# A change to a kernel

A Trainium2 kernel in raw Bass. Each change is traced through the code before it is run; then its result is given, and at the end why.

## The inputs

From the reference program:

~~~python
D_MODEL = 1024
BATCH = 1
SEQ = 256
DEPTH = 1
D_MIX = 512
N_BRANCH = 3
GLA_HEADS = 4
GLA_DK = 64
GLA_DV = 128
GLA_RANK = 16
GLA_TAU = 16.0
GLA_CHUNK = 64
POOL_WINDOWS = (2, 4, 8, 16)
POOL_GROUPS = 4
POOL_GC = D_MIX // POOL_GROUPS
MOBA_HEADS = 8
MOBA_DH = D_MIX // MOBA_HEADS
MOBA_BLOCK = 256
MOBA_TOPK = 3
MOBA_QBLOCK = 128
D_FF = -(-8 * D_MODEL // (3 * 256)) * 256
EPS = 1e-6
NEG = -1e30
IN_SIZES = (GLA_HEADS * GLA_DK, GLA_HEADS * GLA_DK, GLA_HEADS * GLA_DV, GLA_RANK,
            GLA_HEADS * GLA_DV, D_MIX, D_MIX, D_MIX, D_MIX, N_BRANCH * D_MODEL)
D_IN = sum(IN_SIZES)
D_FF_2 = 2816
HEAD_DIM = 64
NSA_HEADS = 8
NSA_KV_GROUPS = 2
NSA_HPG = NSA_HEADS // NSA_KV_GROUPS
CMP_BLOCK = 32
CMP_STRIDE = 16
CMP_HIDDEN = 256
SEL_BLOCK = 64
SEL_TOP_N = 16
SEL_Q_BLOCK = 64
WINDOW = 512
WIN_Q_BLOCK = 128
FOX_HEADS = 8
FOX_Q_BLOCK = 128
MEM_LEN = 256
MEM_HEADS = 4
MEM_HEAD_DIM = D_MODEL // MEM_HEADS
NUM_BUCKETS = 32
MAX_DISTANCE = 128
RMS_EPS = 1e-6
def setup_inputs(seed=0):
    out = dict(first_inputs(seed))
    for name, value in second_inputs(seed + 1).items():
        if name != "x":
            out[name + "_2"] = value
    return out
def setup_inputs(seed=0):
    import zlib
    import numpy as np
    out = dict(_drawn_inputs(seed))
    spreads = {}
    factors = {'gla_b_g': 2.933,
     'ffn1_norm_2': 8.0,
     'mix_norm_2': 8.0,
     'cmp_pos_k_2': 8.0,
     'cmp_pos_v_2': 3.42,
     'mem_q_norm_2': 8.0,
     'mem_kv_norm_2': 8.0,
     'ffn2_norm_2': 23.991,
     'final_norm_2': 8.378}
    for name, (base, spread) in spreads.items():
        noise = np.random.default_rng([zlib.crc32(name.encode()), seed]).standard_normal(out[name].shape)
        drawn = base * np.exp(spread * noise) if base else spread * noise
        out[name] = __import__('jax').numpy.asarray(drawn.astype(out[name].dtype))
    for name, factor in factors.items():
        out[name] = (out[name] * factor).astype(out[name].dtype)
    return out
~~~

## The kernel

This version passes the check below. Parts that the changes do not touch are left out, as marked.

~~~python
import itertools
from contextlib import ExitStack
import numpy as np
import concourse.bass as bass
from concourse import mybir
F32 = mybir.dt.float32
F32R = mybir.dt.float32r
U8 = mybir.dt.uint8
ALU = mybir.AluOpType
ACT = mybir.ActivationFunctionType
AX = mybir.AxisListType.X
NEG = -1e30
EPS = 1e-6
T = 256
D = 1024
# ... lines 16 to 23 left out
    return np.concatenate([np.arange(a, b) for a, b in spans])
def weight_chunks():
# ... lines 26 to 44 left out
    def memory(n):
# ... lines 46 to 72 left out
    units, chunks, at, held = [], {}, 0, []
# ... lines 74 to 88 left out
MASKS = [1, 2, 4, 8, 16, 32, 64]
C_ID, C_CM, C_INV, C_ROW, C_RST = 0, 128, 512, 576, 577
C_ALL = 577 + 256
def constants():
    f = np.float32
    c = np.zeros((128, C_ALL), f)
# ... lines 95 to 101 stand in the diff
    c[:, C_RST:C_RST + 256] = (np.arange(256) % 64 != 0)
    t = np.arange(128)
    s = t[:, None]
    masks = [(s // (2 * m) == t // (2 * m)) & (s % (2 * m) < m) & (t % (2 * m) >= m) for m in MASKS]
    masks = np.stack(masks + [s == t], 1).astype(np.uint8).reshape(128, 8 * 128)
    slope = (2.0 ** (-8.0 * (np.arange(8) + 1) / 8)).astype(f)
    parts = []
    for qb in range(2):
# ... lines 110 to 112 left out
        parts.append(np.where(k <= tq, b, NEG).astype(f).reshape(128, -1))
    alibi = np.concatenate(parts, 1)
    hot = np.zeros((33, 512), f)
    dist = 255 - np.arange(512)
    n = np.maximum(dist, 0)
    large = 16 + (np.log(np.maximum(n, 1).astype(f) / f(16)) / f(np.log(8.0)) * f(16)).astype(np.int32)
# ... lines 119 to 128 stand in the diff
    COLS[_n] = (sum(w for _, w in COLS.values()), _w)
N_COLS = sum(w for _, w in COLS.values())
class Signal:
    counting = True
    def __init__(self, sem):
        self.sem, self.n, self.value = sem, 0, {}
    def did(self, *key):
        self.n += 1
        if Signal.counting:
            self.value[key] = self.n
        assert self.value[key] == self.n, (self.sem.name, key)
        return self.sem, 1
    def at(self, *key):
        return self.sem, self.value.get(key, 0) if Signal.counting else self.value[key]
# ... lines 143 to 145 left out
    def at(self):
        return self.sem, 16 * self.times
class Line:
    def __init__(self, e):
        self.e, self.seen = e, {}
    def wait_ge(self, sem, value):
        if self.seen.get(sem.name, 0) < value:
            self.seen[sem.name] = value
            self.e.wait_ge(sem, value)
# ... lines 155 to 160 left out
class Banks:
    def __init__(self, tiles, full, out):
        self.tiles, self.sem_full, self.sem_out, self.where = tiles, full, out, {}
# ... lines 164 to 166 left out
    def take(self, ring, *key):
        first, n = (0, 4) if ring == "big" else (4, 4)
# ... lines 169 to 171 left out
        self.where[key] = (b, self.uses[b])
# ... lines 173 to 181 left out
    def filled(self, *key):
        return self.sem_full[self.where[key][0]], 1
    def out(self, *key):
        b, n = self.where.get(key, (4, 0))
        return self.sem_out[b], n
    def emptied(self, *key):
        return self.sem_out[self.where.get(key, (4, 0))[0]], 1
class Split:
    def __init__(self, hi, lo, first, ready, second=None):
        self.hi, self.lo, self.first, self.ready, self.second = hi, lo, first, ready, second
    def of(self, f, n):
        hi, lo, first = self.second if self.second and f >= 4 else (self.hi, self.lo, self.first)
# ... lines 194 to 205 left out
for _n in range(4):
    PRODUCTS[f"gg{_n}"] = ("a", "n3")
for _n in range(2):
    for _name, _of in (("br0", "gla"), ("br1", "pool"), ("br2", "yc"), ("wo", "mixed"), ("up1", "ofox"), ("up0", "onsa"),
                       ("mo", "y"), ("co", "co"), ("f0dn", "f0"), ("f1dn", "f1"), ("f2dn", "f2")):
        PRODUCTS[f"{_name}{_n}"] = ("a", _of)
for _n in range(11):
# ... lines 213 to 219 stand in the diff
for _i in (3, 5, 6):
    STEPS[f"first{_i}"], STEPS[f"second{_i}"] = 2, 3 if _i == 5 else 4
for _i in range(3):
    for _n in range(11):
        STEPS[f"turn{_i}_{_n}"] = 3
THEN = {"fox": ("sel", 0), "sel": ("win", 2)}
def order(chunks, n_units):
    left, split = {}, [0]
# ... lines 228 to 246 left out
    def do(name):
        yield "do", name, 0, 0
# ... lines 249 to 300 left out
    moba = False
    for n in range(6):
        yield from product(f"gt{n}")
        if not moba and "gla" not in left:
            spawn("pool")
            spawn("moba")
            moba = True
# ... lines 308 to 327 left out
    for c in range(11):
        yield from product(f"f1gu{c}", {0: {2: lambda: do("put_by")}, 3: {1: lambda: do("mixer2")}}.get(c, {}))
        spawn(f"turn1_{c}")
        if c == 4:
            spawn("rel")
    yield from product("f1dn0", {10: drain})
# ... lines 334 to 340 stand in the diff
    spawn("gf_tokens")
    spawn("decay")
    for name in ("vf", "kf"):
        yield from product(name)
    spawn("fox")
# ... lines 346 to 351 left out
    yield from drain("fox")
# ... lines 353 to 355 left out
    yield from drain("cmp", "sel", "win")
# ... lines 357 to 376 left out
def build(nc, io):
    with ExitStack() as ctx:
# ... lines 379 to 385 left out
            def new(self, name, shape, dt=F32, off=None):
                size = (int(np.prod(shape[1:])) * (1 if dt == U8 else 4) + 31) // 32 * 32
                o = self.off if off is None else off
                if off is None:
                    self.off += size
                assert max(self.off, o + size) <= limit, (name, self.off - limit)
                return nc.alloc_sbuf_tensor_at(self.tag + name, shape, dt, offset=o)
# ... lines 393 to 403 left out
        cst = fix.new("cst", [128, C_ALL])
# ... lines 405 to 451 left out
        alibi = m1.new("alibi", [128, 8 * 384], off=r2 + 16384)
# ... lines 453 to 466 left out
        xrow = ff.new("xrow", [128, 2, 512], off=late)
        assert ff.off <= late
        m2 = Region("m2_", arena)
# ... lines 470 to 476 stand in the diff
        PT2 = m2.new("PT", [128, 16, 128])
        w1_off = m2.off
        w1 = [m2.new(f"w1{i}", [128, 16, 256], off=w1_off + 16384 * i) for i in range(2)]
        y2 = m2.new("y", [128, 2, D])
        P0 = m2.new("P0", [128, 8, 128], off=m2.off)
        ytmp = m2.new("ytmp", [128, 2, 512])
        PcT = m2.new("PcT", [128, 8, 128])
        gg = m2.new("gg", [128, 2, 2048])
        u_hi, u_lo = m2.new("u_hi", [128, 8, T], F32R), m2.new("u_lo", [128, 8, T], F32R)
        P0f, PT0f = (m2.new(n, [128, 8, 128], off=u.manual_sbuf_range[0]) for n, u in (("P0f", u_hi), ("PT0f", u_lo)))
# ... lines 487 to 492 stand in the diff
        w2v = m2.new("w2v", [128, 2, 64])
        gel = [m2.new(f"gel{i}", [128, 2, 30], off=whi[1][i].manual_sbuf_range[1]) for i in range(2)]
        Pc = m2.new("Pc", [128, 2, 8, 16], off=m2.off)
# ... lines 496 to 503 left out
        fx = m2.new("fx", [128, 3, 256], off=onsa.manual_sbuf_range[0])
        quarter = [m2.new(f"quarter{i}", [128, 256], off=onsa.manual_sbuf_range[0] + 3072 * (1 - i)) for i in range(2)]
        folding = m2.new("folding", [128, 32], off=whi[1][2].manual_sbuf_range[1])
        hot = m2.new("hot", [128, 512], off=onsa.manual_sbuf_range[0])
# ... lines 508 to 513 stand in the diff
        oT_hi = cm.new("oT_hi", [128, 8, T], F32R)
        oT_lo = cm.new("oT_lo", [128, 8, T], F32R)
        cm.off += 8192
        cqT = cm.new("cqT", [128, 8, T])
# ... lines 518 to 528 left out
        def bcast(ap, n):
            return bass.AP(tensor=ap.tensor, offset=ap.offset, ap=[[0, 128], [1, n]])
# ... lines 531 to 533 left out
        ps = Banks(banks, [sem(f"bank{i}_full") for i in range(8)], [sem(f"bank{i}_out") for i in range(8)])
# ... lines 535 to 537 left out
        def signal(name):
            signals.append(Signal(sem(name)))
            return signals[-1]
# ... lines 541 to 545 left out
        gated = signal("gates_mixed")
        silu, hid_v, hid_h, hid_l = (signal(n) for n in ("ffn_silu", "ffn_product", "ffn_upper", "ffn_lower"))
        rms_v = signal("rms_product")
        gla_a, gla_v = signal("gla_activations"), signal("gla_elementwise")
        pool_g, pool_v = signal("pool_windows"), signal("pool_difference")
# ... lines 551 to 563 stand in the diff
        units, chunks, _ = unit_plan()
        plan = list(order(chunks, len(units)))
        ends = {name: chunks[name][-1] for name in chunks}
        loaded = {u: PRODUCTS[name][0] != "a" for name in chunks for u in chunks[name]}
        def slot(ws, u):
            return ws[loaded[u]][u % NSPL]
        class Norm:
# ... lines 571 to 574 left out
            def wide(self, p=128, n=2):
# ... lines 576 to 619 left out
        def score_pairs(name, qb):
            lower, upper = ((0, 2, 4, 6), (1, 3, 5, 7)) if name in ("moba", "fox") else ((0, 1, 2, 3), (4, 5, 6, 7))
            if qb == 0:
                return [((0, lower), (1, upper))]
            return [((0, lower[:2]), (1, upper[:2])), ((2, lower[2:]), (3, upper[2:]))]
# ... lines 625 to 630 left out
        PB2 = {"moba": ((P01, Pb1), (PT01, PT1)), "fox": ((P0f, Pb2), (PT0f, PT2)), "sel": ((P0, Pb2), (PcT, PT2)), "win": ((P0, Pb2), (PcT, PT2))}
        FEATURES = {"moba": "yc", "fox": "ofox", "win": "onsa"}
        def stat_of(name, what, qb):
# ... lines 634 to 641 stand in the diff
            going = {}
            for what, name, j, u in plan:
                if what == "split":
                    if split:
                        split(u)
                elif what == "unit":
                    if unit:
                        unit(name, j, u)
                elif what == "end":
                    if name in (end or {}):
                        end[name]()
                elif what == "do":
                    if name in (do or {}):
                        do[name]()
                elif name in (tasks or {}):
                    if name not in going:
                        going[name] = tasks[name]()
                    next(going[name], None)
            for name, task in going.items():
                assert next(task, "over") == "over", name
        def tensor(q):
            e = q.e
            ps.restart()
            def unit(name, j, u):
# ... lines 666 to 676 left out
                first, last = j == 0, j == len(ids) - 1
                if u < NFIRST:
                    for k in range(kt):
                        q.wait_ge(*xs.ready(k0 + k))
                        q.wait_ge(*w_lo.at(u, k))
                        for f in range(n // 128):
                            o = out[f // 2][:, 256 * (f % 2):256 * (f % 2) + 256]
                            c = slice(128 * f, 128 * f + 128)
                            e.matmul(o, hi[:, k, c], xs.h(k0 + k), start=first and k == 0 and f % 2 == 0, stop=False,
                                     skip_group_check=True)
                            e.matmul(o, lo[:, k, c], xs.h(k0 + k), start=False, stop=False, skip_group_check=True)
                            r = e.matmul(o, hi[:, k, c], xs.l(k0 + k), start=False, stop=last and k == kt - 1,
                                         skip_group_check=True)
                    r.then_inc(*used.did(u))
                    return
                for k in range(kt):
                    q.wait_ge(*xs.ready(k0 + k))
# ... lines 694 to 705 left out
                elif kind == "b":
                    for f in range(n // 128):
                        o = out[f // 2][:, 256 * (f % 2):256 * (f % 2) + 256]
                        c = slice(128 * f, 128 * f + 128)
                        for k in range(kt):
                            e.matmul(o, hi[:, k, c], xs.h(k0 + k), start=first and k == 0 and f % 2 == 0, stop=False,
                                     skip_group_check=True)
                            e.matmul(o, lo[:, k, c], xs.h(k0 + k), start=False, stop=False, skip_group_check=True)
                            r = e.matmul(o, hi[:, k, c], xs.l(k0 + k), start=False, stop=last and k == kt - 1,
                                         skip_group_check=True)
# ... lines 716 to 761 left out
            def rest(i):
                for _ in range(gaps(i)):
                    yield
                across(i)
            def gla():
# ... lines 767 to 776 left out
                for pr in range(2):
                    for _ in range(4):
                        yield
                    for pair in range(4):
                        ss = [ps.take("small", "gla_level", 2 * pr + par, pair) for par in range(2)]
                        for par in range(2):
                            q.wait_ge(*ps.empty("gla_level", 2 * pr + par, pair))
                        q.wait_ge(*gla_v.at("scaled", pr, pair // 2))
                        for i in range(4):
                            lv, w = 2 * pair + i // 2, slice(128 * (i % 2), 128 * (i % 2) + 128)
                            for par in range(2):
                                pa = slice(64 * par, 64 * par + 64)
# ... lines 789 to 791 left out
                                if i == 3:
                                    r.then_inc(*ps.filled("gla_level", 2 * pr + par, pair))
                        if pair < 3:
                            yield
                    for par in range(2):
                        pa, h = slice(64 * par, 64 * par + 64), 2 * pr + par
# ... lines 798 to 821 left out
            def pool():
                for _ in range(4):
                    yield
                for g in range(0, 4, 2):
                    s = ps.take("small", "x", "pool", g // 2)
                    q.wait_ge(*ps.empty("x", "pool", g // 2))
                    q.wait_ge(*land["wpl"].at())
                    q.wait_ge(*pool_g.at("edges"))
                    q.wait_ge(*pool_v.at(3))
# ... lines 831 to 837 stand in the diff
                    q.wait_ge(*ps.empty(name, "scores", qb, g))
# ... lines 839 to 857 stand in the diff
                    for i, (h, k) in enumerate(blocks(qb)[b:b + 4]):
                        r = e.transpose(s[:, 128 * i:128 * i + 128], Ps[qb][:, h, 128 * k:128 * k + 128], ident)
                    r.then_inc(*ps.filled(name, "turned", qb, b))
                def values(qb):
# ... lines 862 to 865 left out
                    q.wait_ge(*values_ready)
                    for f in range(4):
                        for k in range(qb + 1):
                            for half_ in range(2):
                                h = 2 * f + half_
                                r = e.matmul(s[64 * half_:64 * half_ + 64, 128 * f:128 * f + 128], value(h, k),
                                             PTs[qb][:, h * (qb + 1) + k, :], start=f == 0 and k == 0, stop=k == qb,
                                             skip_group_check=True, tile_position=(0, 64 * half_))
# ... lines 874 to 899 left out
            def moba():
                for _ in range(3):
                    yield
                def score(o, h, qb, L):
                    pa = slice(64 * (h % 2), 64 * (h % 2) + 64)
                    return e.matmul(o, mq[pa, h // 2, 128 * qb:128 * qb + 128], mk[pa, h // 2, 0:L], start=True, stop=True)
                yield from together("moba", score, lambda h, k: mv[:, k, 64 * h:64 * h + 64],
                                     [ps.out("mq", 1), ps.out("mk", 1)], ps.out("mv", 1))
# ... lines 908 to 920 stand in the diff
                    q.wait_ge(*ps.empty("cmp1", i))
                    q.wait_ge(*land[f"w1{i}"].at())
                    q.wait_ge(*kv_v.at("rows", i))
# ... lines 924 to 960 left out
                ss = [ps.take("small", "cmp", "scores", i) for i in range(2)]
# ... lines 962 to 964 left out
                q.wait_ge(*ps.out("qn", 1))
                for ti in range(4):
                    for qb, n in enumerate((7, 15)):
                        for g in range(2):
                            pa = slice(64 * g, 64 * g + 64)
# ... lines 970 to 1000 left out
            def selected(w, name):
                def score(o, h, qb, L):
                    pa, ti = tile_of(h)
# ... lines 1004 to 1007 left out
            def rel_bias():
# ... lines 1009 to 1018 left out
                q.wait_ge(*land["hot"].at())
                q.wait_ge(*land["tbl"].at())
                q.wait_ge(*tbl_v.at("masked"))
                e.matmul(s[0:8, :], tbl[0:33, :], hot[0:33, :], start=True, stop=True).then_inc(*ps.filled("table"))
                for _ in range(6):
                    yield
            def memory():
# ... lines 1026 to 1038 left out
            def mem_head(h):
                s = ps.take("small", "mem", "scores", h)
                q.wait_ge(*ps.empty("mem", "scores", h))
# ... lines 1042 to 1047 left out
                r.then_inc(*ps.filled("mem", "scores", h))
# ... lines 1049 to 1051 left out
                q.wait_ge(*ps.empty("mem", "turned", h))
                q.wait_ge(*normed.at("mem", h))
                for i in range(4):
                    r = e.transpose(s[:, 128 * i:128 * i + 128], cP[:, i // 2, h, 128 * (i % 2):128 * (i % 2) + 128], ident)
                r.then_inc(*ps.filled("mem", "turned", h))
# ... lines 1057 to 1059 left out
                q.wait_ge(*ps.out("mem", "turned", h))
# ... lines 1061 to 1067 left out
            def first(i):
# ... lines 1069 to 1088 left out
            def new(i, n):
                for t in range(2):
                    q.wait_ge(*x_at(i, n, t))
                half(i, n)
            run(q, unit=unit,
                do={"begin": begin,
                    **{f"new{i}_{n}": lambda i=i, n=n: new(i, n) for i in (1, 2) for n in range(2)}},
                tasks={"gla": gla, "pool": pool, "moba": moba, "fox": fox, "cmp": cmp, "sel": lambda: selected(0, "sel"),
# ... lines 1097 to 1104 left out
        def scalar(q):
            e = q.e
            def split(u):
# ... lines 1108 to 1165 left out
            def out_rms(i, name, n):
                ss = small("all", 4, "rms", i, "ss")
# ... lines 1168 to 1228 left out
            def decay():
                bf = cols[0:8, COLS["mix_b_forget_2"][0]:COLS["mix_b_forget_2"][0] + 1]
                for i in range(2):
                    q.wait_ge(*land[f"rel{i}"].at())
                q.wait_ge(*ps.out("gf", 0))
                e.activation(fx[0:8, 0, :], gfT[0:8, :], ACT.Abs, bias=bf).then_inc(*fox_a.did("abs"))
                q.wait_ge(*fox_a.at("abs"))
                q.wait_ge(*fox_v.at("min"))
                e.activation(fx[0:8, 0, :], fx[0:8, 0, :], ACT.Exp, scale=-1.0).then_inc(*fox_a.did("exp"))
                q.wait_ge(*fox_a.at("exp"))
                e.activation(fx[0:8, 0, :], fx[0:8, 0, :], ACT.Ln, bias=1.0).then_inc(*fox_a.did("ln"))
            def together(name):
                Ps, PTs = PB2[name]
                def softmax_of(qb, heads, *key):
                    nm, total = stat_of(name, "minus", qb), stat_of(name, "sums", qb)
                    q.wait_ge(*peak.at(name, *key))
                    for h in heads:
                        P = Ps[qb][:, h, 0:128 * (qb + 1)]
                        r = e.activation(P, P, ACT.Exp, bias=nm[:, h:h + 1], accum_out=total[:, h:h + 1])
                    r.then_inc(*expd.did(name, *key))
                def copied(qb, b):
                    q.wait_ge(*ps.full(name, "turned", qb, b))
                    e.activation(PTs[qb][:, b:b + 4, :], ps.tile(name, "turned", qb, b)[:, :].rearrange("p (i t) -> p i t", i=4),
                                 ACT.Copy).then_inc(*ps.emptied(name, "turned", qb, b))
                def upper_of(qb):
                    if name in FEATURES:
                        w = slice(128 * qb, 128 * qb + 128)
                        if name == "win":
                            src = onsa[:, :, w]
                            q.wait_ge(*ps.out("win", "values", qb))
                        else:
                            src = ps.tile(name, "values", qb)[:, :].rearrange("p (f t) -> p f t", f=4)
                            q.wait_ge(*ps.full(name, "values", qb))
                        hi, _ = parts[FEATURES[name]].of(0, 4)
                        e.activation(hi[:, :, w], src, ACT.Copy).then_inc(*x_hi.did(FEATURES[name], qb))
                yield
                softmax_of(0, range(8), 0)
                yield
                softmax_of(1, score_heads(name, 0), 1, 0)
                yield
                softmax_of(1, score_heads(name, 1), 1, 1)
                yield
                if name == "moba":
                    yield
                copied(0, 0)
                yield
                yield
                upper_of(0)
                copied(1, 0)
                yield
                copied(1, 8)
                yield
                yield
                upper_of(1)
# ... lines 1283 to 1321 left out
                s, mx, total = ps.tile("mem", "scores", h), small("m2", 2, "mem", "peak", h), small("m2", 2, "mem", "sums", h)
# ... lines 1323 to 1330 left out
                e.activation(cPT[:, h, :, :], ps.tile("mem", "turned", h)[:, :].rearrange("p (i t) -> p i t", i=4),
                             ACT.Copy).then_inc(*ps.emptied("mem", "turned", h))
# ... lines 1333 to 1347 left out
            def new(i, n):
                half(i, n)
                if n:
                    for n in range(2):
                        for t in range(2):
                            q.wait_ge(*x_at(i, n, t))
                        squares(i, n)
# ... lines 1355 to 1396 left out
            run(q, split=split, end=ended,
# ... lines 1398 to 1401 left out
                tasks={"gla": gla, "pool": pool, "moba": moba, "fox": lambda: together("fox"), "decay": once(decay), "cmp": cmp, "sel": lambda: together("sel"), "win": lambda: together("win"), "memory": memory,
# ... lines 1403 to 1407 left out
        def vector(q):
            e = q.e
            def split(u):
# ... lines 1411 to 1456 left out
            def rest(i):
                root_sum(i)
                for _ in range(before_root(i)):
                    yield
                rstd(norms[i].r, 2, "all", i)
                diagonal(i)
                for _ in range(gaps(i) - before_root(i)):
                    yield
                across(i)
# ... lines 1466 to 1514 left out
            def sum_of(i):
                ss, s2, r = (small("all", n, "rms", i, w) for n, w in ((4, "ss"), (2, "s2"), (2, "r")))
# ... lines 1517 to 1541 left out
            def turn(i, c):
# ... lines 1543 to 1549 left out
                e.tensor_tensor(hid_lo[:, 2 * c:2 * c + 2, :], h, hid_hi[:, 2 * c:2 * c + 2, :].bitcast(F32),
                                ALU.subtract).then_inc(*hid_l.did(i, c))
            def gla():
# ... lines 1553 to 1563 left out
                e.tensor_tensor(lmn[:, :, :], lmn[:, :, :], lab[:, :, :], ALU.subtract).then_inc(*gla_v.did("logs"))
                q.wait_ge(*gla_v.at("logs"))
                q.wait_ge(*land["cst"].at())
# ... lines 1567 to 1590 left out
                e.tensor_tensor(lE[:, 7, :, 0:64], two.to_broadcast([128, 2, 64]), b[:, :, 0:64],
                                ALU.subtract).then_inc(*gla_v.did("levels"))
                for _ in range(2):
                    yield
                for pr in range(2):
                    q.wait_ge(*gla_a.at("decay", pr))
# ... lines 1597 to 1611 left out
                    for pair in range(4):
                        for i in range(2):
                            for h in range(2 * pr, 2 * pr + 2):
                                if i:
                                    q.wait_ge(*gla_v.at("level", h, 2 * pair))
                                elif pair:
                                    q.wait_ge(*ps.out("gla_level", h, pair - 1))
                                q.wait_ge(*ps.full("gla_level", h, pair))
                                e.copy_predicated(
                                    acc[:, 0:2, h, :], msk[:, 2 * pair + i, :].unsqueeze(1).to_broadcast([128, 2, 128]),
                                    ps.tile("gla_level", h, pair)[:, 256 * i:256 * i + 256].rearrange("p (j t) -> p j t", j=2)
                                    ).then_inc(*(ps.emptied("gla_level", h, pair) if i else gla_v.did("level", h, 2 * pair)))
# ... lines 1624 to 1628 left out
                for j in range(2):
# ... lines 1630 to 1633 left out
                    q.wait_ge(*root.at("gla", j))
# ... lines 1635 to 1641 left out
            def pool():
                yield
                q.wait_ge(*pool_g.at("windows"))
                for g in range(4):
                    e.scalar_tensor_tensor(out=pp[:, g, :], in0=(t1, t2)[g % 2][:, g, 16:272], scalar=1.0 / (2 << g),
                                           in1=pu[:, g, 16:272], op0=ALU.mult, op1=ALU.subtract).then_inc(*pool_v.did(g))
# ... lines 1648 to 1652 left out
            def moba():
                for _ in range(3):
                    yield
                yield from together("moba", [land["alibi"].at(), ps.full("x", "gla", 1)])
            def decay():
                bf = cols[0:8, COLS["mix_b_forget_2"][0]:COLS["mix_b_forget_2"][0] + 1]
                q.wait_ge(*fox_a.at("abs"))
# ... lines 1660 to 1673 stand in the diff
                    L = 128 * (qb + 1)
                    mx, nm = stat_of(name, "peak", qb), stat_of(name, "minus", qb)
                    for g, heads in score_pairs(name, qb)[n]:
# ... lines 1677 to 1689 left out
                def normalise(qb, n, part, *key):
# ... lines 1691 to 1709 left out
                    e.tensor_tensor(P, P, by.unsqueeze(by.ndim).to_broadcast(list(P.shape)), ALU.mult).then_inc(*normed.did(name, *key))
# ... lines 1711 to 1714 left out
                def result(qb):
# ... lines 1716 to 1718 left out
                    if name in ("sel", "win"):
                        q.wait_ge(*(ps.out("sel", "values", qb) if name == "win" else ps.out("cmp", "values", qb)))
# ... lines 1721 to 1723 left out
                def lower_of(qb, src, signal_, first_):
# ... lines 1725 to 1729 left out
                    e.tensor_tensor(lo[:, :, w], src, hi[:, :, w].bitcast(F32), ALU.subtract).then_inc(*signal_)
# ... lines 1731 to 1763 left out
            def cmp():
# ... lines 1765 to 1775 left out
                for g in range(2):
                    pa = slice(64 * g, 64 * g + 64)
# ... lines 1778 to 1780 left out
                for i in range(2):
                    q.wait_ge(*land[f"rel{i}"].at())
                for qb, n in enumerate((7, 15)):
                    o, L = (0, 128) if qb == 0 else (1024, 256)
# ... lines 1785 to 1787 left out
                        s = ps.tile("cmp", "scores", i)[:, 64 * qb:64 * qb + 64].rearrange("p (h c) -> p h c", h=4)[:, :, 0:n]
# ... lines 1789 to 1797 left out
                    e.tensor_tensor(P, P, spread(mx, n), ALU.subtract).then_inc(*peak.did("cmp", qb))
                yield
                for qb, n in enumerate((7, 15)):
# ... lines 1801 to 1808 left out
                    if qb == 0:
                        q.wait_ge(*nsa_v.at("gate", "cmp", 0))
                        q.wait_ge(*land["cst"].at())
                        e.tensor_scalar(cc, cc, cst[:, C_ROW:C_ROW + 1], None, ALU.mult).then_inc(*nsa_v.did("first rows"))
                    q.wait_ge(*(nsa_v.at("gate", "cmp", 1) if qb else nsa_v.at("first rows")))
                    P = Pc[:, qb, :, 0:n]
                    e.tensor_tensor(P, P, spread(cc, n), ALU.mult).then_inc(*normed.did("cmp", qb))
# ... lines 1816 to 1819 left out
                                      ps.tile("cmp", "turned", qb, i)[0:n, :].rearrange("p (h t) -> p h t", h=4)
# ... lines 1821 to 1824 left out
                                  ps.tile("cmp", "values", qb)[:, :].rearrange("p (f t) -> p f t", f=4)
# ... lines 1826 to 1836 left out
            def rel_bias():
# ... lines 1838 to 1846 left out
            def memory():
# ... lines 1848 to 1862 left out
            def rows_of(i, swapped):
# ... lines 1864 to 1868 left out
                for g in range(2):
                    half_ = 1 - g if swapped else g
                    pa = slice(64 * half_, 64 * half_ + 64)
# ... lines 1872 to 1881 left out
            def mem_head(h):
                mx, total, rec = (small("m2", 2, "mem", w, h) for w in ("peak", "sums", "inverse"))
                q.wait_ge(*ps.full("mem", "scores", h))
                e.tensor_reduce(mx, ps.tile("mem", "scores", h)[:, :].rearrange("p (i t) -> p i t", i=2), AX,
                                ALU.max).then_inc(*mem_v.did("max", h))
# ... lines 1887 to 1890 left out
                e.reciprocal(rec, total).then_inc(*ps.emptied("mem", "scores", h))
                q.wait_ge(*ps.out("mem", "scores", h))
                e.tensor_tensor(cP[:, :, h, :], cP[:, :, h, :], spread(rec, 256), ALU.mult).then_inc(*normed.did("mem", h))
# ... lines 1894 to 1896 left out
            def first(i):
# ... lines 1898 to 1903 left out
            def end_first():
                yield
                for t in range(2):
                    q.wait_ge(*x_at(7, 0, t))
                    q.wait_ge(*land["row3"].at())
                    e.tensor_tensor(xrow[:, t, :], x[:, t, 0:512], row[:, 0:512], ALU.mult).then_inc(*end_v.did("first", t))
# ... lines 1910 to 1963 left out
            run(q, split=split, end=ended,
                do={"begin": begin, **{f"quarter0_{n}": lambda n=n: lower("n0", 2 * n, 2, norms[0].name) for n in range(4)},
# ... lines 1966 to 1968 left out
                tasks={"gla": gla, "pool": pool, "moba": moba, "fox": fox, "decay": once(decay), "cmp": cmp, "sel": lambda: selected(0, "sel"), "win": lambda: selected(1, "win"), "rel": rel_bias, "memory": memory,
# ... lines 1970 to 1974 left out
        def gpsimd(q):
# ... lines 1976 to 1982 left out
            def rest(i):
                q.wait_ge(*sums.at(i))
                power(norms[i].r, norms[i].s2, 2, 1.0 / D, "all", i)
                for _ in range(gaps(i)):
                    yield
# ... lines 1988 to 1992 left out
            def memory():
# ... lines 1994 to 1996 left out
            def gla():
# ... lines 1998 to 2003 left out
            def pool():
# ... lines 2005 to 2020 left out
                q.wait_ge(*land["cst"].at())
# ... lines 2022 to 2028 left out
                q.wait_ge(*pool_v.at(3))
                for g in range(4):
                    r = e.tensor_tensor(pp[:, g, 0:16], inv[:, 16 * g:16 * g + 16], pu[:, g, 16:32], ALU.subtract)
# ... lines 2032 to 2044 stand in the diff
            e = q.e
            def load(name, out, in_):
                e.dma_start(out, in_).then_inc(land[name].sem, 16)
# ... lines 2048 to 2052 left out
            def split(u):
                q.wait_ge(*w_lo.at(u, len(pieces(u)) - 1))
                fetch(u + NRAW)
            def moba():
                q.wait_ge(*ps.out("x", "gla", 1))
                q.wait_ge(*ps.out("x", "gla", 0))
# ... lines 2059 to 2065 left out
            def row2():
                x_is_new(1)
                load("row2", row[:, :], bcast(io["norm_ffn_post"], D))
            def mixer2():
                q.wait_ge(*land["ck_out"].at())
                q.wait_ge(*land["cv_out"].at())
                for i, n in enumerate(("cmp_pos_k_2", "cmp_pos_v_2")):
                    load(f"pos{i}", ps_nat[0:16, i, :], io[n].rearrange("a (i r) d -> (a i) (r d)", r=2))
                load("hot", hot[0:33, :], io["c_hot"])
                load("tbl", tbl[0:32, :], io["rel_bias_table_2"])
# ... lines 2076 to 2084 stand in the diff
                load("scr", scr, Xr[0:8, :])
                for _ in range(3):
                    yield
                q.wait_ge(*land["scr"].at())
                load("wide", wide, bcast(scr, 4096))
                for _ in range(3):
                    yield
                q.wait_ge(*land["wide"].at())
                for qb in range(2):
                    L = 128 * (qb + 1)
                    src = bass.AP(tensor=wide.tensor, offset=255 - 128 * qb, ap=[[4095, 128], [512, 8], [1, L]])
                    load(f"rel{qb}", rel[:, (0, 1024)[qb]:(1024, 3072)[qb]].rearrange("p (h k) -> p h k", h=8), src)
            def across_halves():
# ... lines 2098 to 2102 left out
            def load_w1():
# ... lines 2104 to 2110 left out
            def memory():
                q.wait_ge(*ps.out("moba", "values", 1))
# ... lines 2113 to 2116 left out
            def put_by():
# ... lines 2118 to 2125 left out
            def recall():
                for qb in range(2):
                    q.wait_ge(*ps.out("fox", "values", qb))
                q.wait_ge(*land["ck_out"].at())
                load("ck", ckT_back[:, :, :].rearrange("p f t -> p (f t)"), kept_ck)
                q.wait_ge(*land["cv_out"].at())
                load("cv", cv_back[:, :, :].rearrange("p k d -> p (k d)"), kept_cv)
            def late_constants():
# ... lines 2134 to 2138 left out
            def row3():
# ... lines 2140 to 2149 left out
            for i in range(4):
# ... lines 2151 to 2155 left out
                for c, sem in enumerate((land["raw0"].sem, s_raw[0])):
                    src = bass.AP(tensor=io["wflat"].tensor, offset=off + n * c, ap=[[2 * n, 128], [1, n]])
                    e.dma_start(raw[0][:, n * c:n * c + n], src).then_inc(sem, 16)
            for t in range(2):
# ... lines 2160 to 2168 stand in the diff
        Signal.counting = False
        for s in signals:
            s.n = 0
# ... lines 2172 to 2213 left out
def kernel(**inputs):
# ... lines 2215 to 2218 left out
    io = {n[3:]: nc.dram_tensor(n, a.shape, mybir.dt.from_np(a.dtype), kind="ExternalInput").ap()
          for n, a in arrays.items()}
    io["out"] = nc.dram_tensor("out", (1, T, D), F32, kind="ExternalOutput").ap()
# ... lines 2222 to 2224 left out
~~~

## The check

Each version is built for the chip and then run in the instruction-level simulator with its race detector on. The run must end, and the outputs must be finite and agree with the reference within bounds. A version can fail by a data race, a semaphore race, a deadlock, NaN or inf, wrong values, a read of memory that it has not written, or a refusal by the build. The simulator fills memory that was never written with NaN and refuses most reads of bytes that still belong to an earlier tile. The race detector takes semaphore waits and drains, with what follows from them, as order. Queue order serves between TensorE's matmuls and transposes, except in the row-tile case below; on another engine it does not order a compute instruction's write after an earlier compute instruction's read, whatever the distance. It also counts as data races, when nothing orders them, two engines on one PSUM bank and 32-partition quadrant, reads included; two matmuls from different row tiles of one tiling mode into one bank and quadrant; and two Pool instructions in which different Q7 cores both read or both write the same 16 partitions, the cores being counted from each operand's start partition. A wait on an engine's compute instruction covers its earlier compute instructions. Most reads of SBUF or PSUM bytes last written under another tensor's name are refused, padding included.

## Change 1, to the kernel above

~~~diff
--- before.py
+++ after.py
@@ -95,7 +95,6 @@
     c[:, C_ID:C_ID + 128] = np.eye(128, dtype=f)
     q = np.arange(128)[:, None]
     c[:, C_CM:C_CM + 128] = np.where(np.arange(128)[None] <= q, 0, NEG)
-    c[:, C_CM + 128:C_CM + 384] = np.where(np.arange(256)[None] <= q + 128, 0, NEG)
     for g in range(4):
         c[:, C_INV + 16 * g:C_INV + 16 * g + 16] = 1.0 / np.minimum(np.arange(16) + 1, 2 << g).astype(f)
     c[:, C_ROW] = (np.arange(128) >= 31)
@@ -119,10 +118,7 @@
     bucket = np.where(n < 16, n, np.minimum(large, 31))
     for u in range(512):
         hot[bucket[u] if dist[u] >= 0 else 32, u] = 1
-    sel = np.zeros((8, 8, 128), f)
-    for h in range(8):
-        sel[h, h] = -1
-    return {"c_cst": c, "c_masks": masks, "c_alibi": alibi, "c_hot": hot, "c_sel": sel.reshape(8, 1024)}
+    return {"c_cst": c, "c_masks": masks, "c_alibi": alibi, "c_hot": hot}
 COLS = {}
 for _n, _w in (("norm_mix_pre", 8), ("norm_ffn_pre", 8), ("pool_scale", 4), ("gla_b_g", 2), ("ffn1_norm_2", 8),
                ("mix_norm_2", 8), ("mem_q_norm_2", 8), ("mem_kv_norm_2", 8), ("ffn2_norm_2", 8), ("mix_b_forget_2", 1)):
@@ -213,7 +209,7 @@
     for _name, _of in (("f0", "n1"), ("f1", "n2"), ("f2", "n6")):
         PRODUCTS[f"{_name}gu{_n}"] = ("b", _of)
 NORMS = ("norm_mix_pre", "norm_ffn_pre", "ffn1_norm_2", "mix_norm_2", "mem_kv_norm_2", "mem_q_norm_2", "ffn2_norm_2")
-STEPS = {"gla": 26, "pool": 5, "moba": 14, "fox": 10, "decay": 1, "cmp": 11, "sel": 10, "win": 10, "mixed_first": 3, "mixed_second": 2, "rel": 8, "memory": 16, "w1": 13,
+STEPS = {"gla": 26, "pool": 5, "moba": 14, "fox": 10, "decay": 4, "cmp": 11, "sel": 10, "win": 10, "mixed_first": 3, "mixed_second": 2, "rel": 8, "memory": 16, "w1": 13,
          "gf_tokens": 2, "y_first": 1, "y_second": 1, **{f"mem{h}": 4 for h in range(4)}, "end_first": 2}
 for _i in range(7):
     STEPS[f"rest{_i}"] = 4
@@ -334,7 +330,6 @@
     spawn("first3")
     yield from product("f1dn1")
     yield from drain()
-    yield from do("sel_in")
     spawn("w1")
     yield from product("qf", {1: at_once("second3")})
     yield from product("gf")
@@ -470,7 +465,7 @@
         ck_off = m2.off
         qf, kf = m2.new("qf", [128, 4, T]), m2.new("kf", [128, 4, T])
         vf = m2.new("vf", [128, 2, 512])
-        sel = m2.new("sel", [128, 8, 128])
+        dec0 = m2.new("dec0", [128, 8, 128])
         ckT_back = m2.new("ckT", [128, 8, T], off=ck_off)
         cv_back = m2.new("cv", [128, 2, D], off=ck_off + 8192)
         Pb2 = m2.new("Pb", [128, 8, T])
@@ -487,6 +482,8 @@
         qn = m2.new("qn", [128, 4, T])
         ksw = m2.new("ksw", [128, 2, T])
         vsw = m2.new("vsw", [128, 2, 256])
+        dec = m2.new("dec", [128, 8, T], off=qn.manual_sbuf_range[0])
+        assert m2.off == dec.manual_sbuf_range[1]
         rel = m2.new("rel", [128, 8 * 384])
         R = [m2.new(f"R{i}", [128, 16, 32]) for i in range(2)]
         w2k = m2.new("w2k", [128, 2, 128])
@@ -508,6 +505,7 @@
         tbl = m2.new("tbl", [128, 8])
         Xr = m2.new("Xr", [128, 512], off=onsa.manual_sbuf_range[0] + 2048)
         scr = nc.dram_tensor("scratch", [8, 512], F32).ap()
+        decays = nc.dram_tensor("decays", [8, T], F32).ap()
         wide = nc.dram_tensor("wide", [128, 4096], F32).ap()
         kept_ck, kept_cv = (nc.dram_tensor(n, [128, 2048], F32).ap() for n in ("kept_ck", "kept_cv"))
         cm = Region("cm_", arena + 16384)
@@ -551,13 +549,14 @@
         gr_a, gr_v, pu_z = signal("gate_silu"), signal("gate_scaled"), signal("pool_margin")
         peak, expd, recip = signal("row_peaks"), signal("row_exponentials"), signal("row_reciprocals")
         normed = signal("rows_normalised")
+        fox_g = signal("fox_biases")
         fox_a, fox_v, nsa_v, nsa_a = (signal(n) for n in ("fox_activations", "fox_decay", "nsa_small", "nsa_gelu"))
         tbl_v, kv_v, mem_v, mem_a = (signal(n) for n in ("table_row", "kv_scaled", "mem_small", "mem_exponentials"))
         end_v, end_a = signal("end_products"), signal("end_scaled")
         half_done = signal("last_product_first_tokens")
         land = {n: Landing(sem("l_" + n)) for n in (
             "raw0", "xT0", "xT1", "xT2", "xT3", "memT", "x0", "x1", "ident", "cst", "cols", "msk", "wg2", "wpl", "gnw", "row", "alibi", "row2", "pos0", "pos1", "hot",
-            "tbl", "w2k0", "w2k1", "w2v", "mem", "sel", "scr", "wide", "rel0", "rel1", "row3", "ck_out",
+            "tbl", "w2k0", "w2k1", "w2v", "mem", "decays", "dec", "scr", "wide", "rel0", "rel1", "row3", "ck_out",
             "cv_out", "ck", "cv")}
         land["kvx"] = Landing(sem("l_kvx"), 2)
         land.update({f"w1{i}": Landing(sem(f"l_w1{i}"), 4) for i in range(2)})
@@ -634,8 +633,7 @@
             return small("m1" if name == "moba" else "m2", 8, "attention", name, what, qb)
         def bias_of(name, qb, h):
             if name == "fox":
-                o, L = (0, 128) if qb == 0 else (128, 256)
-                return cst[:, C_CM + o:C_CM + o + L]
+                return (dec if qb else dec0)[:, h, :]
             o, L = (0, 128) if qb == 0 else (1024, 256)
             return (alibi if name == "moba" else rel)[:, o + L * h:o + L * h + L]
         def run(line, unit=None, split=None, end=None, do=None, tasks=None):
@@ -831,7 +829,7 @@
                     for i in range(2):
                         r = e.matmul(s[:, 256 * i:256 * i + 256], wpl[:, g + i, :], pp[:, g + i, :], start=True, stop=True)
                     r.then_inc(*ps.filled("x", "pool", g // 2))
-            def scores_of(name, pair, qb, score, ready, decay=None):
+            def scores_of(name, pair, qb, score, ready):
                 L = 128 * (qb + 1)
                 ss = [ps.take("small", name, "scores", qb, g) for g, _ in pair]
                 for g, _ in pair:
@@ -839,19 +837,15 @@
                 for w in ready:
                     q.wait_ge(*w)
                 heads = pair[0][1]
-                if decay:
-                    for s, (_, heads) in zip(ss, pair):
-                        for i, h in enumerate(heads):
-                            decay(s[:, i * L:i * L + L], h, L, i == 0)
                 for i in range(len(heads)):
                     for s, (g, heads) in zip(ss, pair):
                         r = score(s[:, i * L:i * L + L], heads[i], qb, L)
                         if i == len(heads) - 1:
                             r.then_inc(*ps.filled(name, "scores", qb, g))
-            def together(name, score, value, ready, values_ready, decay=None):
+            def together(name, score, value, ready, values_ready):
                 Ps, PTs = PB2[name]
                 def scores(qb, n):
-                    scores_of(name, score_pairs(name, qb)[n], qb, score, ready, decay)
+                    scores_of(name, score_pairs(name, qb)[n], qb, score, ready)
                 def turned_p(qb, b):
                     s = ps.take("small", name, "turned", qb, b)
                     q.wait_ge(*ps.empty(name, "turned", qb, b))
@@ -908,13 +902,9 @@
             def fox():
                 def score(o, h, qb, L):
                     pa = slice(64 * (h % 2), 64 * (h % 2) + 64)
-                    return e.matmul(o, qf[pa, h // 2, 128 * qb:128 * qb + 128], kf[pa, h // 2, 0:L], start=False, stop=True,
-                                    skip_group_check=True)
-                def decay(o, h, L, first):
-                    e.matmul(o, sel[0:8, h, :], fx[0:8, 2, 0:L], start=first, stop=False, skip_group_check=True)
+                    return e.matmul(o, qf[pa, h // 2, 128 * qb:128 * qb + 128], kf[pa, h // 2, 0:L], start=True, stop=True)
                 yield from together("fox", score, lambda h, k: vf[:, k, 64 * h:64 * h + 64],
-                                     [ps.out("qf", 1), ps.out("kf", 1), land["sel"].at(), fox_v.at("decay")],
-                                     ps.out("vf", 1), decay)
+                                     [ps.out("qf", 1), ps.out("kf", 1)], ps.out("vf", 1))
             def cmp():
                 def first_layer(i):
                     s = ps.take("small", "cmp1", i)
@@ -1660,14 +1650,14 @@
                 e.tensor_scalar(fx[0:8, 1, :], gfT[0:8, :], bf, 0.0, ALU.add, ALU.min).then_inc(*fox_v.did("min"))
                 q.wait_ge(*fox_a.at("ln"))
                 q.wait_ge(*fox_v.at("min"))
-                e.tensor_tensor(fx[0:8, 1, :], fx[0:8, 1, :], fx[0:8, 0, :], ALU.subtract).then_inc(*fox_v.did("logs"))
+                e.tensor_tensor(fx[0:8, 1, :], fx[0:8, 0, :], fx[0:8, 1, :], ALU.subtract).then_inc(*fox_v.did("logs"))
                 q.wait_ge(*fox_v.at("logs"))
                 e.memset(fx[0:8, 0, :], 1.0).then_inc(*fox_v.did("ones"))
                 q.wait_ge(*fox_v.at("ones"))
                 e.tensor_tensor_scan(fx[0:8, 2, :], fx[0:8, 0, :], fx[0:8, 1, :], 0.0, ALU.mult,
                                      ALU.add).then_inc(*fox_v.did("decay"))
             def fox():
-                yield from together("fox", [land["ck_out"].at(), land["cv_out"].at()])
+                yield from together("fox", [land["ck_out"].at(), land["cv_out"].at(), fox_g.at("biases")])
             def together(name, ready):
                 Ps, PTs = PB2[name]
                 def peaks(qb, n, part, *key):
@@ -2032,13 +2022,21 @@
                 r.then_inc(*pool_g.did("edges"))
                 yield
                 yield
+            def decay():
+                for _ in range(2):
+                    yield
+                q.wait_ge(*land["dec"].at())
+                mask = cst[:, C_CM:C_CM + 128].unsqueeze(1).to_broadcast([128, 8, 128])
+                e.tensor_tensor(dec0[:, :, :], dec[:, :, 0:128], mask, ALU.add)
+                e.tensor_tensor(dec[:, :, 128:256], dec[:, :, 128:256], mask, ALU.add).then_inc(*fox_g.did("biases"))
+                yield
             def end():
                 for t in range(2):
                     q.wait_ge(*sums.at("end", t))
                     power(small("all", 1, "end", "r", t), small("all", 1, "end", "s2", t), 1, 1.0 / D, "all", "end", t)
             e.memset(expo[:, :], -0.5).then_inc(*expo_set.did())
             run(q, do={"sum0": lambda: rms(0), "sum1": lambda: rms(1), "end": end},
-                tasks={"gla": gla, "pool": pool, "memory": memory, "rest0": lambda: rest(0), "rest1": lambda: rest(1),
+                tasks={"gla": gla, "pool": pool, "decay": decay, "memory": memory, "rest0": lambda: rest(0), "rest1": lambda: rest(1),
                        "rest2": lambda: rest(2), "second3": lambda: second(3), "second5": lambda: second(5),
                        "second6": lambda: second(6)})
         def sync(q):
@@ -2076,9 +2074,15 @@
                 for i in range(2):
                     load(f"w2k{i}", w2k[:, :, 64 * i:64 * i + 64], io["cmp_k_w2_2"].rearrange("a (k p) d -> p (a k) d", p=128))
                 load("w2v", w2v[:, :, :], io["cmp_v_w2_2"].rearrange("a (k p) d -> p (a k) d", p=128))
-            def sel_in():
+            def decay():
+                yield
+                q.wait_ge(*fox_v.at("decay"))
+                load("decays", decays, fx[0:8, 2, :])
+                yield
                 q.wait_ge(*used.at(ends["f1dn1"]))
-                load("sel", sel[0:8, :, :], io["c_sel"].rearrange("k (h i) -> k h i", h=8))
+                q.wait_ge(*land["decays"].at())
+                load("dec", dec[:, :, :].rearrange("p h k -> p (h k)"), bcast(decays, 8 * T))
+                yield
             def rel_bias():
                 yield
                 q.wait_ge(*ps.out("table"))
@@ -2160,9 +2164,9 @@
                 load(f"x{t}", x[:, t, :], xin[:, t, :])
             load("wg2", wg2[0:16, :], io["gla_w_g2"].rearrange("a r c -> (a r) c"))
             load("ident", cst[:, 0:128], io["c_cst"][:, 0:128])
-            run(q, split=split, do={"late_constants": late_constants, "row2": row2, "mixer2": mixer2, "sel_in": sel_in, "row3": row3, "put_by": put_by, "recall": recall,
+            run(q, split=split, do={"late_constants": late_constants, "row2": row2, "mixer2": mixer2, "row3": row3, "put_by": put_by, "recall": recall,
                             "end": end},
-                tasks={"memory": memory, "moba": moba, "rel": rel_bias, "cmp": across_halves, "w1": load_w1})
+                tasks={"memory": memory, "moba": moba, "rel": rel_bias, "decay": decay, "cmp": across_halves, "w1": load_w1})
         Signal.counting = True
         for program in (tensor, scalar, vector, gpsimd, sync):
             program(Line(Silent()))
~~~

### Trace

1. Inventory of the diff, in order.
- `constants()`: `c[:, C_CM + 128:C_CM + 384]` is no longer filled. `c_sel` is gone.
- `STEPS["decay"]` goes from 1 to 4. The `sel_in` step leaves the plan.
- `sel` [128,8,128] becomes `dec0`, same shape and place. `dec` [128,8,256] is laid over `qn`, `ksw` and `vsw`. DRAM gains `decays` [8,256].
- Signal `fox_biases` is new. Landing `sel` is replaced by `decays` and `dec`.
- `bias_of("fox")` reads `dec0` or `dec`.
- TensorE: the decay matmuls go, with their waits on `land["sel"]` and `fox_v.at("decay")`. Score matmuls use `start=True`.
- VectorE: the sign of the log row flips, and `fox` also waits on `fox_g`.
- GpSimd: a new `decay` task with two adds. Sync: a new `decay` task with two DMAs.

2. Is the arithmetic the same? Before, `fx[1] = min(z,0) - ln(1+exp(-|z|))`, which is log sigmoid. The scan made its running sum c, and `sel` held -1, so each score got -c[k]. Now `fx[1] = ln(...) - min`, the negated log. The scan, 1.0 * state + fx[1], gives -c, and it is added as a bias. The sign agrees.

3. Masks. For qb=0, `dec0 = dec[:, :, 0:128] + mask`, with k <= q allowed. For qb=1 the query is 128+q. Keys 0..127 are all allowed and stay unmasked. Keys 128..255 need k-128 <= q, which is the same triangle added to `dec[:, :, 128:256]`. Head h=0 and head h=7 both receive it through the broadcast. `bias_of` returns [128,128] and [128,256] as before. Does anyone still read the dropped constant columns? The only printed reader was the old `bias_of`; the array starts as zeros, so nothing is undefined either.

4. Space. `qn` is 4*256*4 = 4096 bytes, `ksw` 2048, `vsw` 2048: 8192 together, all multiples of 32. `dec` is 8*256*4 = 8192. A tensor given `off=` does not move `m2.off`, so the assert compares equal numbers. `dec0` is 4096 bytes, like `sel`. No growth.

5. Scores in PSUM. For qb=0 four heads of 128 columns fill one 2 KiB bank; for qb=1 two heads of 256 do. Each score is now one complete matmul with `start=True`. The Trainium skill's PSUM page says `first_mm` clears bits over the bank and not data, so head 0's finished values survive head 2's start. Heads are split `(0,2,4,6)` and `(1,3,5,7)`, so each bank sees one row tile: even heads read partitions 0..63 and go to one bank, odd heads to the other. The removed K=8 matmuls at partition 0 had touched both banks; their absence adds no conflict.

6. DMA chain. Sync waits for `fox_v.at("decay")`, then copies `fx[0:8,2,:]` (8 x 1 KiB) to `decays`. It waits for the full landing, 16, before the broadcast load. Its source has 2048 contiguous elements repeated on 128 partitions; the destination view is [128,2048]. Each landing semaphore has one DMA, so no two increments mix.

7. What occupied `dec` and `dec0` before? The load waits for `used.at(ends["f1dn1"])`. It also follows the scan, hence the `gf` product, earlier VectorE work and, through `fox_a.at("ln")`, earlier ScalarE work. Source copies for `ck_out` and `cv_out`: `mixer2`, on the same sync line and earlier in the plan, already waited for both. GpSimd writes `dec0` only after `dec` landed, so it inherits all of this.

8. GpSimd neighbours. The first add reads `dec[:, :, 0:128]` and writes `dec0`; the second updates columns 128..255. Their byte ranges do not meet, and both start at partition 0, so each core keeps its own 16 partitions. Operands are SBUF. `cst` landing was waited for in `pool`. The increment is on the second add only; a wait on it covers the first under the check's rule.

9. Can VectorE read too early? `together("fox", [..., fox_g.at("biases")])` adds the wait to the list given to the softmax. Its exact place is left out, but that list previously guarded buffer reuse before the first peak work.

10. Step counts and deadlock. Sync `decay` yields three times and ends on the fourth `next`; GpSimd yields 2 + 1, also three. Four steps exhaust both, so the closing assert holds. VectorE and ScalarE use `once(decay)` and act early. Sync's second step waits for work of an earlier step. In step 3 sync issues `dec` without needing GpSimd, and GpSimd waits for it. `fox` is spawned only after products `vf` and `kf`; a 2816-row product reaches index 10, suggesting 256 rows a unit, so two 1024-row products give about eight units for four steps. The spawner's body is left out, but nothing printed forms a cycle.

11. The `fx` row. It lies in `onsa`. Who rewrites it while the DMA reads? `Xr` covers bytes 2048 on, used by `rel`, and ScalarE waits for both `rel` landings first. `win` writes `onsa` after fox results, which follow `biases`, `dec` and `decays` in turn.

12. Reuse of `dec0`. `cv_back` starts 8192 bytes past `ck_off` and covers `vf` and `dec0`. `recall` waits for fox values to be evacuated. Those follow TensorE's transposes, which follow `normed`, which VectorE signals after the peaks that read `dec0`. Ordered.

13. Reuse of `dec` by `qn`, `ksw`, `vsw`. Their evacuations must follow the last fox peak of qb=1. ScalarE's `softmax_of(1, ..., 1, 1)` waits for that peak in the fourth step of fox, so a ScalarE write later in its line is ordered; TensorE products after the last transposes are too. The product order after `spawn("fox")` and the evacuating lines are left out. A product of four units started with fox would end about when that wait is passed; a narrower one put first could be too early. Nothing printed shows such an order.

14. Removed waits. TensorE lost `land["sel"]` and the decay wait. Its scores now read only `qf` and `kf`, both covered by `ps.out`. No leftover use of `sel` or `sel_in` is printed.

15. Weighing. Mathematics, sizes, step counts and the DMA chain close. The riskiest new access is `dec` over `qn`/`ksw`/`vsw`, closed on the printed side by the `peak` wait in `softmax_of`, with the rest depending on omitted product order. The forecast is a pass; if it fails, a data race on that overlay is the likeliest form.

Verdict before the run: it passes the check (chance of passing: 75 in 100).

### Result

The version passed the check. It also gave the right result on a Trainium2 chip.

## Why change 1 passed

A near version failed with a data race:

~~~text
RaceCondition: Single-core race (core 0)
WRITE(m2_dec_148) without proper synchronization with prior op WRITE(m2_w11_142) that updates l_w11 to 16, but this WRITE only waited on l_w11 >= 0. Both are SDMA packets (numbered per (queue, engine) ring, over the whole run, in the order their producers registered them): prior is packets on HWDGE queue of SP (qSPDynamicHW) engines 0,1,2,3,4,5,6,7,8,9,10,11,12,13,14,15 (#269 on engine 0); current is packets on HWDGE queue of SP (qSPDynamicHW) engines 0,1,2,3,4,5,6,7,8,9,10,11,12,13,14,15 (#273 on engine 0): same ring (engine 0), but no packet from #269 up to (not including) #273 carries DMB o [cut]
[cut]
~~~

From that version to this one:

~~~diff
--- before.py
+++ after.py
@@ -478,5 +478,4 @@
         PcT = m2.new("PcT", [128, 8, 128])
         gg = m2.new("gg", [128, 2, 2048])
-        dec = m2.new("dec", [128, 8, T], off=gg.manual_sbuf_range[0])
         u_hi, u_lo = m2.new("u_hi", [128, 8, T], F32R), m2.new("u_lo", [128, 8, T], F32R)
         P0f, PT0f = (m2.new(n, [128, 8, 128], off=u.manual_sbuf_range[0]) for n, u in (("P0f", u_hi), ("PT0f", u_lo)))
@@ -484,4 +483,6 @@
         ksw = m2.new("ksw", [128, 2, T])
         vsw = m2.new("vsw", [128, 2, 256])
+        dec = m2.new("dec", [128, 8, T], off=qn.manual_sbuf_range[0])
+        assert m2.off == dec.manual_sbuf_range[1]
         rel = m2.new("rel", [128, 8 * 384])
         R = [m2.new(f"R{i}", [128, 16, 32]) for i in range(2)]
~~~

The likeliest break was the place chosen for `dec`, because its load is issued while the `w1` task spawned earlier still has DMAs out. From `w1_off`, `w1[1]` covers bytes 16384 to 32768. `y2` (8192), `ytmp` (4096) and `PcT` (4096) put `gg` at 16384 too, so the near version's `dec` lay on the first half of `w1[1]`. Its message names that pair: the write of `m2_dec` against the write of `m2_w11` that takes `l_w11` to 16, with `l_w11 >= 0` the only wait. Sharing the SP ring did not help. The Trainium skill's DMA page gives the deciding rule: one queue does not order two DMAs' writes; a completion semaphore does.

Here `off=qn.manual_sbuf_range[0]` puts `dec` past `gg`, `u_hi` and `u_lo`, at bytes 49152 to 57344. It shares nothing with `w1`, and `assert m2.off == dec.manual_sbuf_range[1]` keeps it below `rel`. The waits printed in its sync task before its load are `fox_v.at("decay")`, `used.at(ends["f1dn1"])` and `land["decays"].at()`, none of which is a wait on `w1`. The later writers of `qn`, `ksw` and `vsw` are left out; the pass shows the simulator found them ordered. A wait on `w1` alone would likely not have saved the near version, since `cmp` reads those weights later (not run).

The trace in hindsight. Step 13 examined the overlay of `dec` on `qn`, `ksw` and `vsw`, which step 15 picked as the riskiest place, and step 4's 8192 = 4096 + 2048 + 2048 holds. The gap is in steps 7 and 10: neither compares the `dec` load with the `w1` loads on the same sync line, the neighbour that broke the near version; disjoint bytes close it. Step 9 rested on the left-out place of the `fox_g` wait, step 10 on a guessed unit count, and steps 7 and 13 on unseen earlier tenants, evacuations and product order. The result settles those doubts for this schedule in the simulator.

To carry over. When a new DMA destination is laid over an existing region by `off=`, compute its byte range against every buffer whose load may still be in flight or whose data is read later, because issue on the same queue does not order the writes.
